# A change to a kernel

A Trainium2 kernel in Tile for eight cores. Each change is traced through the code before it is run; then its result is given, and at the end why.

## The inputs

From the reference program:

~~~python
D_MODEL = 1024
BATCH = 1
SEQ = 128
DEPTH = 2
DEC_BATCH = 1
DEC_SEQ = 1024
PAST_LEN = 128
GRID_W = 64
HEAD_DIM = 64
N_ATT_HEADS = 4
ATT_WIDTH = N_ATT_HEADS * 2 * HEAD_DIM
N_FOURIER_GROUPS = 4
FOURIER_GROUP_DIM = 64
FOURIER_WIDTH = N_FOURIER_GROUPS * FOURIER_GROUP_DIM
N_GMLP_HEADS = 4
GMLP_HEAD_DIM = 64
GMLP_WIDTH = N_GMLP_HEADS * GMLP_HEAD_DIM
CHUNK = 128
MIX_WIDTH = ATT_WIDTH + FOURIER_WIDTH + GMLP_WIDTH
IN_WIDTH = 4 * ATT_WIDTH + 2 * FOURIER_WIDTH + 3 * GMLP_WIDTH
ROPE_THETA = 10000.0
DEEPNORM_ALPHA = (2.0 * DEPTH) ** 0.25
DEEPNORM_BETA = (8.0 * DEPTH) ** -0.25
LN_EPS = 1e-5
RMS_EPS = 1e-5
BLOCK_Q = 128
kernel_name = 'hybrid_diffattn_fnet_gmlp_flow_step'
_drawn_inputs = setup_float32
def setup_float32(seed: int = 0) -> dict:
    key = jax.random.key(0)
    ks = jax.random.split(key, 20)
    f32 = jnp.float32
    def nrm(k, shape, s):
        return jax.random.normal(k, shape, f32) * s
    return {
        'x_prompt': nrm(ks[0], (BATCH, SEQ, D_MODEL), 1.0),
        'x_sample': nrm(ks[1], (DEC_BATCH, DEC_SEQ, D_MODEL), 1.0),
        'c': nrm(ks[2], (DEC_BATCH, D_MODEL), 1.0),
        'cache_k': nrm(ks[3], (DEC_BATCH, DEPTH, N_ATT_HEADS, PAST_LEN, 2 * HEAD_DIM), 1.0),
        'cache_v': nrm(ks[4], (DEC_BATCH, DEPTH, N_ATT_HEADS, PAST_LEN, 2 * HEAD_DIM), 1.0),
        'c_ctx': nrm(ks[5], (D_MODEL,), 1.0),
        'w_ada': nrm(ks[6], (DEPTH, D_MODEL, 3 * D_MODEL), D_MODEL ** -0.5),
        'b_ada': nrm(ks[7], (DEPTH, 3 * D_MODEL), 0.02),
        'w_in': nrm(ks[8], (DEPTH, D_MODEL, IN_WIDTH), D_MODEL ** -0.5),
        'w_out': nrm(ks[9], (DEPTH, MIX_WIDTH, D_MODEL), DEEPNORM_BETA * MIX_WIDTH ** -0.5),
        'lam_q1': nrm(ks[10], (DEPTH, HEAD_DIM), 0.1),
        'lam_k1': nrm(ks[11], (DEPTH, HEAD_DIM), 0.1),
        'lam_q2': nrm(ks[12], (DEPTH, HEAD_DIM), 0.1),
        'lam_k2': nrm(ks[13], (DEPTH, HEAD_DIM), 0.1),
        'subln_w': 1.0 + nrm(ks[14], (DEPTH, 2 * HEAD_DIM), 0.02),
        'fourier_w': nrm(ks[15], (DEPTH, N_FOURIER_GROUPS, FOURIER_GROUP_DIM, FOURIER_GROUP_DIM), FOURIER_GROUP_DIM ** -0.5),
        'gmlp_ws': nrm(ks[16], (DEPTH, N_GMLP_HEADS, CHUNK, CHUNK), CHUNK ** -0.5),
        'gmlp_bs': nrm(ks[17], (DEPTH, N_GMLP_HEADS, CHUNK), 0.02),
        'ln_g': 1.0 + nrm(ks[18], (DEPTH, D_MODEL), 0.02),
        'ln_b': nrm(ks[19], (DEPTH, D_MODEL), 0.02),
    }
def setup_float32(seed=0):
    import zlib
    import numpy as np
    out = dict(_drawn_inputs(seed))
    spreads = {}
    factors = {'cache_k': 6.319,
     'cache_v': 5.984,
     'lam_q1': 8.0,
     'lam_k1': 8.0,
     'lam_q2': 5.034,
     'lam_k2': 4.164,
     'subln_w': 8.0,
     'gmlp_bs': 8.0}
    for name, (base, spread) in spreads.items():
        noise = np.random.default_rng([zlib.crc32(name.encode()), seed]).standard_normal(out[name].shape)
        drawn = base * np.exp(spread * noise) if base else spread * noise
        out[name] = __import__('jax').numpy.asarray(drawn.astype(out[name].dtype))
    for name, factor in factors.items():
        out[name] = (out[name] * factor).astype(out[name].dtype)
    return out
def setup_inputs():
    return {k: jnp.asarray(v).astype(jnp.bfloat16) for k, v in setup_float32(0).items()}
~~~

## The kernel

This version passes the check below. Parts that the changes do not touch are left out, as marked.

~~~python
import math
import numpy as np
import ml_dtypes
import concourse.bass as bass
from concourse import mybir
from concourse.replica_groups import get_cc_xor_peer_info
BF = mybir.dt.bfloat16
F32 = mybir.dt.float32
I32 = mybir.dt.int32
ALU = mybir.AluOpType
ACTF = mybir.ActivationFunctionType
AX = mybir.AxisListType
G8 = [list(range(8))]
SH = ("core_a", "core_b", "hbm")
R = 144
# ... lines 16 to 24 left out
def _consts():
# ... lines 26 to 35 left out
    per = np.zeros((8, 128, 288 + 2048), np.float64)
# ... lines 37 to 56 left out
def op(bank=None, after=(), since=None, cols=None, **alts):
    if "P" in alts and cols is None:
        cols = alts["P"] * 2400.0
    return bank, after, since, alts, cols
class Streams:
# ... lines 62 to 67 left out
    def reset(self, phase=0.0, prio={}):
        self.t = dict.fromkeys("PAVG", 0.0)
        self.ev = {}
        self.streams = []
        self.cur = 0.0
        self.owner = {}
        self.prio = prio
        self.phase = phase
        self.cols = {-1: 3100.0, -2: 3100.0}
        self.bank = dict.fromkeys(("z0", "z1") + self.GROUPS["S0"] + self.GROUPS["S1"], 0.0)
# ... lines 78 to 93 left out
    def spawn(self, gen, name):
        r = next(gen, None)
        if r is not None:
            self.streams.append([gen, self.prio.get(name, 0.0), self.cur, r, name])
    def done(self, name):
        self.ev[name] = self.cur
    def free(self, tile):
        for k in self.owner.pop(id(tile))[0]:
            self.bank[k] = self.cur
    def start(self, ready, after, since):
        ts = [self.ev.get(a) if not isinstance(a, float) else a for a in after]
# ... lines 105 to 114 left out
    def run(self):
        while self.streams:
            best = None
            for i, (g, prio, ready, (kind, after, since, alts, cols), name) in enumerate(self.streams):
                t0 = self.start(ready, after, since)
# ... lines 120 to 122 left out
                if kind:
# ... lines 124 to 126 left out
                    t0, ks = max(t0, f[0]), f[1]
# ... lines 128 to 133 left out
            _, i, e, b, d, ks = best
            st = self.streams[i]
            since, cols = st[3][2], st[3][4]
# ... lines 137 to 153 left out
def kernel(tc, ins, outs):
    nc = tc.nc
    V, S, T, P, Y = nc.vector, nc.scalar, nc.tensor, nc.gpsimd, nc.sync
# ... lines 157 to 159 left out
    with tc.sbuf_pool(name="w", bufs=1) as W, tc.sbuf_pool(name="a", bufs=1) as A, \
# ... lines 161 to 169 left out
        def shaped(a, shape, dt=F32):
            n = math.prod(shape[1:])
            a = (a if dt == F32 else a.bitcast(dt))[0:shape[0], 0:n]
            if len(shape) == 3:
                return a.rearrange("p (a b) -> p a b", a=shape[1])
            if len(shape) == 4:
                return a.rearrange("p (a b c) -> p a b c", a=shape[1], b=shape[2])
            return a
        def zt(shape=None, dt=F32):
            turn[0] ^= 1
            return shaped(bank("z%d" % turn[0]), shape or [128, 512], dt)
        def st():
            turn[1] ^= 1
            return bank("S%d" % turn[1])
        Q = Streams(bank)
        ET = mybir.EngineType
        with tc.manual_schedule(engines={ET.PE, ET.Activation, ET.DVE, ET.SP}):
# ... lines 187 to 227 left out
                t = W.tile([128, 8, 1024], BF, name=f"wout{l}", tag="wout")
# ... lines 229 to 234 left out
            per = W.tile([128, 288 + 2048], BF, name="per")
            per_src = d_per[bass.ds(pid, 1), :, :].rearrange("a p c -> (a p) c")
            ident = com[:, 0:128]
            perm = com[:, 128:256]
            cosT = per[:, 0:128]
            sinT = per[:, 128:256]
# ... lines 241 to 273 left out
            def bm(t, n):
                return t.unsqueeze(1).to_broadcast([t.shape[0], n, t.shape[1]])
# ... lines 276 to 318 left out
            def gather(dst, src, stream, pattern="R p f -> S p R f"):
                with tc.collective(replica_groups=G8, shared_outs=[dst], sems=1, stream=stream) as cc:
                    (recv,) = cc.sems
                    cc.remote_dma_broadcast_einops(dst, src, remote_sem=recv, repeat=pattern)
                    cc.wait_inc(recv, 16, acquire=[dst])
# ... lines 324 to 339 left out
            ld(per[:, 0:288], per_src[:, 0:288], m0i)
            load_win(0, "v", 1024, 512, after=m0i)
            load_win(0, "q", 0, 512)
            v2 = A.tile([34, 128], BF, name="v2")
            P.dma_start(out=v2[0:16, :], in_=ins["ln_g"][:, :].rearrange("l (a b) -> (l a) b", b=128))
            P.dma_start(out=v2[16:32, :], in_=ins["ln_b"][:, :].rearrange("l (a b) -> (l a) b", b=128))
            P.dma_start(out=v2[32:34, :], in_=ins["subln_w"][:, :])
            lamt = A.tile([2, 4, 64], BF, name="lamt")
            for i, n in enumerate(["lam_q1", "lam_k1", "lam_q2", "lam_k2"]):
                P.dma_start(out=lamt[:, i, :], in_=ins[n][:, :])
            ck = A.tile([128, 2, 4, 128], BF, name="ck")
            cv = W.tile([128, 2, 4, 128], BF, name="cv")
            gw = A.tile([128, 2, 4, 128], BF, name="gw")
            wf = A.tile([128, 2, 2, 128], BF, name="wf")
            V.memset(wf[:], 0.0)
            bsT = W.tile([128, 2, 2, R], BF, name="bsT")
            bsf = A.tile([128, 2, 2, 128], BF, name="bsf")
            def load_cache(l):
                ld(out=ck[:, l], in_=ins["cache_k"][0, l].rearrange("h k d -> k h d"))
                ld(out=cv[:, l], in_=ins["cache_v"][0, l].rearrange("h k d -> k h d"))
            load_cache(0)
            def load_small(l):
                ld(out=gw[:, l], in_=ins["gmlp_ws"][l].rearrange("h p q -> p h q"))
                for half in range(2):
                    ld(
                        out=wf[half * 64:half * 64 + 64, l, :, half * 64:half * 64 + 64],
# ... lines 366 to 368 left out
                        in_=ins["gmlp_bs"][l].rearrange("(p h) q -> h p q", h=2)[half].unsqueeze(0).to_broadcast([64, 2, 128]))
            def load_lnp(l):
                g_ = W.tile([128, 1024], BF, name=f"gR{l}", tag="gR")
                b_ = W.tile([128, 1024], BF, name=f"bR{l}", tag="bR")
                ld(out=g_[:], in_=ins["ln_g"][l:l + 1, :].to_broadcast([128, 1024]))
# ... lines 374 to 402 stand in the diff
            lam_init = [0.8 - 0.6 * math.exp(-0.3 * l) for l in range(2)]
            ckT = W.tile([128, 2, 4, 128], BF, name="ckT")
            wsT = W.tile([128, 2, 4, 128], BF, name="wsT")
# ... lines 406 to 415 stand in the diff
                    T.transpose(pp[:, h, :], src[:, h, :], ident)
                (copy or V.tensor_copy)(dst, pp[:])
            qcp = W.tile([128, 4, 32], BF, name="qcp")
            V.memset(qcp[:], 0.0)
            idL = W.tile([128, 2, 128], BF, name="idL")
            qp = W.tile([128, 2, 4, 128], BF, name="qp")
            V.memset(qp[:], 0.0)
            for l in range(2):
# ... lines 424 to 428 left out
                hT = B.tile([128, 8, R], BF, tag="hT", name="hT")
                V.tensor_mul(nc0[:], nc0[:], bl(s1[:, :, 1], 16))
                V.tensor_add(hT[:, :, 128:R], nc0[:], bl(mg[:, 0:8, 1], 16))
                npb = [zt([128, 4, 128], BF) for _ in range(2)]
                for k in range(8):
                    T.transpose(npb[k % 2][:, k // 2, :], nrm[:, k * 128:(k + 1) * 128], ident)
                for k in range(8):
                    src = npb[k % 2][:, k // 2, :]
                    if k % 2 == 0:
                        V.tensor_scalar(hT[:, k, 0:128], src, s1[:, k, 0:1], mg[:, k, 0:1], ALU.mult, ALU.add)
                    else:
                        S.activation(hT[:, k, 0:128], src, ACTF.Identity, bias=mg[:, k, 0:1], scale=s1[:, k, 0:1])
                def proj(ps_ap, wt, col):
                    for k in range(8):
                        T.matmul(ps_ap, wt[:, k, col:col + 128], hT[:, k, :], start=(k == 0), stop=(k == 7))
                def rowproj(ps_ap, wt, c0, n):
                    for k in range(8):
                        T.matmul(ps_ap, hT[:, k, 0:128], wt[:, k, c0:c0 + n], start=(k == 0), stop=(k == 7))
                def ctxproj(ps_ap, wt, col):
                    for k in range(8):
# ... lines 449 to 506 stand in the diff
                    load_win(0, "g", 1536, 512)
                    ld(per[:, 288:], per_src[:, 288:])
                    load_small(0)
                    load_wout(0)
                    gR, bR = load_lnp(0)
                    load_wada(1)
                    for nme, c0, n in (("k", 512, 512), ("v", 1024, 512)):
                        load_win(1, nme, c0, n)
                    load_cache(1)
                    load_small(1)
                    load_win(1, "q", 0, 512)
# ... lines 518 to 547 stand in the diff
                        if a is None:
                            e = yield op(A=.3, V=.36)
                            CP[e](uT[:], z)
                            Q.free(z_)
                            Q.done("u")
                            continue
                        yield op(V=.37)
                        zs = B.tile([128, 2, R], F32, tag={"a": "zsa", "b": "zsb", "c": "ksb", "d": "pk"}[tag], name="zs")
                        V.tensor_scalar_max(zs[:], z, -80.0)
                        Q.free(z_)
                        yield op(A=.34)
                        e = B.tile([128, 2, R], F32, tag={"a": "tha", "b": "thb", "c": "qsb", "d": "pv"}[tag], name="th")
                        S.activation(e[:], zs[:], ACTF.Exp, scale=-1.0)
                        yield op(A=.34)
                        S.activation(e[:], e[:], ACTF.Ln, bias=1.0)
                        yield op(A=.34)
                        S.activation(e[:], e[:], ACTF.Exp, scale=-1.0)
                        g = yield op(V=.38, G=.75)
                        EG[g].tensor_tensor(sg[:, a:a + 2, :], zs[:], e[:], ALU.mult)
# ... lines 567 to 573 stand in the diff
                    yield op(V=1.27)
                    ng = B.tile([128, 1], F32, tag="ls_g", name="ng", bufs=8)
                    V.tensor_reduce(ng[:], s[:, 0:1152], axis=AX.X, op=ALU.max, negate=True)
                    yield op(A=1.2, after=[("aT", 0, j0) for j0 in (0, 5) if h == 3])
                    pe = B.tile([128, 1152], BF, tag="ls_p%d%d" % (h % 3, m), name="pe")
                    sm = B.tile([128, 1], F32, tag="ls_m", name="sm", bufs=8)
                    S.activation(pe[:], s[:, 0:1152], ACTF.Exp, bias=ng[:, 0:1], accum_out=sm[:])
                    probs[h, m] = (pe, sm)
                    Q.free(s)
                    Q.done(("p", h, m))
                def flip(h, aT, j0, n):
                    tp = yield op("z", P=.055 * n)
                    tb = tp.bitcast(BF)
                    for j in range(n):
                        T.transpose(tb[:, 128 * j:128 * j + 128], probs[h, 1][0][:, (j0 + j) * 128:(j0 + j + 1) * 128], ident)
                    e = yield op(A=.055 + .106 * n, V=.065 + .067 * n)
                    CP[e](aT[:, j0:j0 + n, :], tb[:, 0:128 * n].rearrange("p (a b) -> p a b", a=n))
                    Q.free(tp)
                    Q.done(("aT", h, j0))
                def weights(s0, s1_, tag, bufs):
# ... lines 594 to 598 left out
                    V.tensor_scalar(d[:], idL[:, l, :], s0[:, 0:1], r1[:, 0:1], ALU.mult, ALU.mult)
                    return d
                def rms(o_ps, s0, tag, bufs):
                    e_ = B.tile([128, 1], F32, tag=tag + "_e", name="e_", bufs=bufs)
                    P.tensor_scalar(e_[:], s0[:], s0[:, 0:1], 128.0 * EPS, ALU.mult, ALU.mult)
# ... lines 604 to 606 left out
                    S.activation(junk[:], o_ps, ACTF.Square, accum_out=ss[:])
                    yield op(A=.19)
                    S.activation(ss[:], ss[:], ACTF.Ln, bias=e_[:, 0:1])
                    yield op(A=.10)
                    S.activation(ss[:], ss[:], ACTF.Exp, scale=-0.5)
                    return ss
                def values(h):
# ... lines 614 to 620 stand in the diff
                    pa, pb = probs[h, 0][0], probs[h, 1][0]
                    yield op(V=.4)
                    V.tensor_scalar_mul(pb[:], pb[:], s1_[:, 0:1])
                    e = yield op(V=.67, G=3.05)
                    EG[e].tensor_tensor(pb[:], pa[:], pb[:], ALU.add)
                    aT = B.tile([128, 9, 128], BF, tag="aT%d" % (h % 2), name="aT")
                    for j0, n in ((0, 5), (5, 4)):
                        Q.spawn(flip(h, aT, j0, n), "flip%d" % h)
                    tp = yield op("z", P=.55, after=[("aT", h, j0) for j0 in (0, 5)] + ["vall"])
                    o = tp[:, 0:128]
                    for j in range(9):
                        rhs = vall[:, j, 128 * h:128 * h + 128] if j < 8 else cv[:, l, h, :]
                        T.matmul(o, aT[:, j, :], rhs, start=(j == 0), stop=(j == 8))
                    Q.done(("av", h))
                    rs = yield from rms(o, s0, "lr", 4)
# ... lines 636 to 638 left out
                    Q.free(tp)
                    tp = yield op("z", P=.06, after=[("sg", h // 2 * 2)])
                    ob = tp.bitcast(BF)[:, 0:128]
                    T.transpose(ob, osb[:], ident)
                    yield op(V=.2)
                    V.scalar_tensor_tensor(mT[:, h, 0:128], ob, subs[:, l:l + 1], sg[:, h, 0:128], ALU.mult, ALU.mult)
                    Q.free(tp)
                    Q.done(("mT", h))
                kcf = B.tile([128, 4, 8, 16], BF, tag="kcf", name="kcf")
# ... lines 648 to 650 left out
                def tr4(src, dst):
                    z_ = yield op("z", P=.3)
                    z = shaped(z_, [128, 4, 128], BF)
                    for t in range(4):
                        T.transpose(z[:, t, :], src[:, t].rearrange("p r i -> p (r i)") if len(src.shape) == 4 else src[:, t], ident)
                    e = yield op(A=.48, V=.35)
                    CP[e](dst, z)
                    Q.free(z_)
                def norm_cols(src, out):
                    t0 = Q.cur
                    yield op(A=.16)
                    hi = B.tile([128, 8, 16], BF, tag="chi", name="chi")
                    S.copy(hi[:], src)
                    yield op(since=t0, G=.38)
                    sq = B.tile([128, 8, 16], BF, tag="csq", name="csq")
                    P.tensor_tensor(sq[:], src, src, ALU.mult)
                    z_ = yield op("z", P=.2, cols=256.0)
                    ps = shaped(z_, [128, 2, 16])
# ... lines 669 to 674 left out
                    Q.free(z_)
                    yield op(G=.16)
                    v_ = B.tile([128, 16], F32, tag="cv_", name="cv_")
                    P.tensor_tensor(v_[:], m[:, 0, :], m[:, 0, :], ALU.mult)
                    yield op(G=.16)
                    P.tensor_tensor(v_[:], m[:, 1, :], v_[:], ALU.subtract)
                    t0 = Q.cur
                    yield op(A=.19)
                    rs = B.tile([128, 16], F32, tag="crs", name="crs")
                    S.activation(rs[:], v_[:], ACTF.Ln, bias=epsT[:, 0:1])
                    yield op(A=.1)
                    S.activation(rs[:], rs[:], ACTF.Exp, scale=-0.5)
                    yield op(since=t0, G=.38)
                    t = B.tile([128, 8, 16], F32, tag="ct", name="ct")
                    P.tensor_tensor(t[:], src, bm(m[:, 0, :], 8), ALU.subtract)
                    yield op(G=.38)
                    P.tensor_tensor(t[:], t[:], bm(rs[:], 8), ALU.mult)
# ... lines 692 to 699 stand in the diff
                    xa = B.tile([128, 8, 16], F32, tag="xa", name="xa")
                    P.tensor_scalar(xa[:], xc[:], ALPHA, 0.0, ALU.mult, ALU.add)
                    pr = []
                    for m in range(2):
                        z = yield op("z", P=.3)
                        ms = slice(64 * m, 64 * m + 64)
                        for h in range(4):
                            T.matmul(z[32 * h:32 * h + 32, 0:128], qcp[ms, h, :],
                                     kcf[ms, h].rearrange("p r i -> p (r i)"), start=True, stop=True,
# ... lines 709 to 711 left out
                        V.tensor_reduce(ng[:], z[:, 0:128], axis=AX.X, op=ALU.max, negate=True)
# ... lines 713 to 715 left out
                        S.activation(pe[:], z[:, 0:128], ACTF.Exp, bias=ng[:, 0:1], accum_out=sm[:])
                        Q.free(z)
                        pr.append((pe, sm))
                    (p0, s0), (p1, s1_) = pr
                    d = yield from weights(s0, s1_, "cw", 1)
                    b3 = yield op("z", P=.12, after=["vc"])
                    T.matmul(b3[:, 0:128], p0[:], ident, start=True, stop=False)
# ... lines 723 to 725 left out
                    CP[e](aTc[:], b3[:, 0:128])
# ... lines 727 to 730 left out
                    rs = yield from rms(b3[:, 128:256], s0, "cr", 1)
# ... lines 732 to 734 left out
                    Q.free(b3)
                    b3 = yield op("z", P=.06, after=[("sg", 0), ("sg", 2)])
# ... lines 737 to 778 left out
                def context_kv():
# ... lines 780 to 786 left out
                def split_rows():
                    yield op(G=.55, after=["fall"])
                    zf_ = B.tile([128, 4, 8, 16], BF, tag="zfc", name="zfc")
                    P.tensor_copy(zf_[:], fall[:, :, 256:320].rearrange("p r (t i) -> p t r i", t=4))
                    z_ = yield op("z", P=.3)
                    zp = shaped(z_, [128, 512], BF)
                    for t in range(4):
                        T.transpose(zp[:, 128 * t:128 * t + 128], zf_[:, t].rearrange("p r i -> p (r i)"), ident)
                    yield op(A=.27)
                    S.copy(vm[:, 4:8, :].rearrange("p a b -> p (a b)"), zp[:, 256:512])
                    Q.done("vm")
                    yield op(A=.27)
                    S.copy(fc[:], zp[:, 0:256])
                    Q.free(z_)
                    Q.done("fc")
                def fourier():
                    s = yield op("z", P=1.75, after=["fall", "per"])
                    for b in range(2):
                        for j in range(8):
                            T.matmul(s[:, 256 * b:256 * b + 256], fall[:, j, 128 * b:128 * b + 128],
                                     per[:, 288 + 256 * j:544 + 256 * j], start=(j == 0), stop=(j == 7))
                    yield op(A=.48)
                    zf = B.tile([128, 2, 2, R], BF, tag="zf", name="zf")
                    S.copy(zf[:, :, :, 0:128], s[:, 0:512].rearrange("p (a b c) -> p a b c", a=2, b=2))
                    Q.free(s)
                    s2 = yield op("z", P=.1, after=["fc", "cw", ("sg", 4)])
                    for b in range(2):
                        T.matmul(s2[:, 32 * b:32 * b + 32], fc[:, 128 * b:128 * b + 128], per[:, 256:288], start=True, stop=True)
                    yield op(V=.13)
                    V.tensor_copy(zf[:, :, :, 128:R], s2[:, 0:64].rearrange("p (a b c) -> p a b c", a=2, b=2))
                    yield op(P=.3)
                    fp = s2[:, 64:64 + 2 * R].rearrange("p (a b) -> p a b", a=2)
                    for b in range(2):
                        for j in range(2):
                            T.matmul(fp[:, b, :], cw[:, l, b, j, :], zf[:, b, j, :], start=(j == 0), stop=(j == 1))
                    yield op(V=.37)
                    V.tensor_mul(mT[:, 4:6, :], fp, sg[:, 4:6, :])
# ... lines 824 to 835 stand in the diff
                    yield op(V=.07)
                    V.tensor_scalar_mul(vs[:], vs[:], 1.0 / 64)
                    t0 = Q.cur
                    yield op(V=.07)
                    vt = B.tile([128, 8], F32, tag="vt", name="vt")
                    V.tensor_mul(vt[:], vs[:], vs[:])
                    yield op(V=.07)
                    V.scalar_tensor_tensor(vt[:], vq[:], 1.0 / 64, vt[:], ALU.mult, ALU.subtract)
                    yield op(A=.19)
                    S.activation(vt[:], vt[:], ACTF.Ln, bias=epsT[:, 0:1])
                    yield op(A=.1)
                    S.activation(vt[:], vt[:], ACTF.Exp, scale=-0.5)
                    vn = B.tile([128, 8, 64], BF, tag="vn", name="vn")
                    vd = B.tile([128, 8, 64], F32, tag="rq2", name="vd")
                    e = yield op(since=t0, V=.6, G=1.0)
                    EG[e].tensor_tensor(vd[:], vm[:], bl(vs[:], 64), ALU.subtract)
                    e = yield op(V=.6, G=1.0)
                    EG[e].tensor_tensor(vn[:], vd[:], bl(vt[:], 64), ALU.mult)
                    z_ = yield op("z", P=.5, after=["ws", "bs"])
                    sp = shaped(z_, [128, 2, R])
                    for h in range(4):
                        o = sp[64 * (h % 2):64 * (h % 2) + 64, h // 2, :]
                        T.matmul(o[:, 0:128], vn[:, h, :], wsT[:, l, h, :], start=True, stop=True)
                        T.matmul(o[:, 128:R], vn[:, 4 + h, :], wsTo[:, l, h, :], start=True, stop=True)
                    yield op(V=.37)
                    gt_ = B.tile([128, 2, R], BF, tag="gt_", name="gt_")
                    V.tensor_add(gt_[:], sp, bsT[:, l])
                    Q.free(z_)
                    e = yield op(V=.2, G=.75, after=["u"])
                    EG[e].tensor_tensor(gt_[:], gt_[:], uT[:], ALU.mult)
                    e = yield op(V=.2, G=.75, after=[("sg", 6)])
                    EG[e].tensor_tensor(mT[:, 6:8, :], gt_[:], sg[:, 6:8, :], ALU.mult)
# ... lines 868 to 874 stand in the diff
                        gp = yield op("z", P=.22)
                        T.matmul(gp[:], ones1[:], gd[:, 4 * i:4 * i + 4, :], start=True, stop=True)
                        e = yield op(A=.48, V=.6)
                        CP[e](gB[:, 512 * i:512 * i + 512], gp[:])
                        Q.free(gp)
                    Q.done("gB")
                def params_b():
                    yield op(V=.0, after=["small"])
                    yield from tr4(gw[:, l], wsT[:, l])
                    yield op(A=.12)
                    S.copy(wsTo[:, l], wsT[:, l, :, bass.ds(pidp * 16, 16)])
                    Q.done("ws")
                    yield op(A=.27)
                    S.copy(bsT[:, l, :, 0:128], bsf[:, l])
                    yield op(A=.1)
                    S.copy(bsT[:, l, :, 128:R], bsf[:, l, :, bass.ds(pidp * 16, 16)])
                    Q.done("bs")
                    z_ = yield op("z", P=.3)
                    pp = shaped(z_, [128, 2, 2, 128])
                    for pr in range(2):
                        for j in range(2):
                            T.matmul(pp[:, pr, j, :], com[:, 256 + j * 128:384 + j * 128], wf[:, l, pr, :], start=True, stop=True)
                    e = yield op(A=.48, V=.6)
                    CP[e](cw[:, l], pp)
                    Q.free(z_)
                    Q.done("cw")
                def tail():
                    s = yield op("S", P=1.75, after=["mixf", "mixg", "wout"] + [("p", h, m) for h in range(4) for m in range(2)])
# ... lines 903 to 905 left out
                    for h in range(3):
                        yield op(P=.45, after=[("mT", h)])
# ... lines 908 to 911 left out
                    ts = []
# ... lines 913 to 918 left out
                    sl = [slice(0, 512), slice(512, 1024)]
# ... lines 920 to 934 left out
                    t0 = Q.cur
# ... lines 936 to 951 left out
                    if l == 0:
                        bs = B.tile([128, 2, 6], F32, tag="ln128_b", name="ln128b")
                        for i in range(2):
                            yield op(since=ts[i], V=.6)
                            V.bn_stats(bs[:, i, :], xn[:, sl[i]])
# ... lines 957 to 961 left out
                        S.activation(rs[:], mv[:, 1:2], ACTF.Ln, bias=epsT[:, 0:1])
                        yield op(A=.1)
                        S.activation(rs[:], rs[:], ACTF.Exp, scale=-0.5)
                        n = B.tile([128, 1024], BF, tag="nrm128", name="nrm")
                        t0 = Q.cur
                        for i in range(2):
                            yield op(since=t0, V=.25)
                            V.tensor_scalar(n[:, sl[i]], xn[:, sl[i]], mv[:, 0:1], rs[:, 0:1], ALU.subtract, ALU.mult)
                        xrn.append(n)
                        Q.done("end")
                def keep_warm():
                    while "end" not in Q.ev:
                        z = yield op("z", P=.22)
                        if "end" not in Q.ev:
                            T.matmul(z, onesk[:], wz[:], start=True, stop=True)
                        Q.free(z)
                def prep_next():
                    z_ = yield op("z", P=.3, cols=50.0, after=["wada1"])
                    mp = shaped(z_, [128, 3, 2])
# ... lines 981 to 986 left out
                    Q.free(z_)
                    gather(modg[1][:], m1[:].rearrange("p a b -> p (a b)"), "m")
                def prep_keys():
                    yield op(V=.0, after=["ck1"])
                    yield from tr4(ck[:, 1], ckT[:, 1])
# ... lines 992 to 997 stand in the diff
                for h in range(4):
                    Q.spawn(values(h), "values%d" % h)
                for job in (("wgf", w["gf"], 0, 4, "a"), ("wu", w["u"], 0, None, "a"), ("wg", w["g"], 0, 0, "c"),
                            ("wgm", w["gm"], 0, 6, "b"), ("wg", w["g"], 256, 2, "d")):
                    Q.spawn(gates(job), "gate%s" % job[3])
                for g_ in (context(xc, l == 1), context_kv(), split_rows(), fourier(), gmlp(), gate_row(), params_b(), tail(), keep_warm()) + ((prep_next(), prep_keys()) if l == 0 else ()):
                    Q.spawn(g_, g_.__name__)
# ... lines 1005 to 1011 left out
            xs_all = W.tile([128, 8, 1024], BF, name="xs_all", tag="wkv")
# ... lines 1013 to 1027 left out
~~~

## The check

Each version is built for the chip and then run in the instruction-level simulator with its race detector on. The run must end, and the outputs must be finite and agree with the reference within bounds. A version can fail by a data race, a semaphore race, a deadlock, NaN or inf, wrong values, a read of memory that it has not written, or a refusal by the build. The simulator fills memory that was never written with NaN and refuses most reads of bytes that still belong to an earlier tile. Tile gives a tile its slot at its first write; tiles of one tag take their slots in the order in which the code first writes them, while other ready work may be reordered; a deadlock over slots is found when the kernel is built.

## Change 1, to the kernel above

~~~diff
--- before.py
+++ after.py
@@ -374,29 +374,6 @@
                 ld(out=b_[:], in_=ins["ln_b"][l:l + 1, :].to_broadcast([128, 1024]))
                 return g_, b_
             RL = (("f", 2048), ("m", 2816), ("gf", 2304), ("u", 2560), ("gm", 3072))
-            def params_phases():
-                v2p = zt([128, 34], BF)
-                T.transpose(v2p[:], v2[:], ident[0:34, 0:34])
-                V.tensor_copy(v2T[:], v2p[:])
-                ones2 = A.tile([2, 128], F32, name="ones2")
-                V.memset(ones2[:], 1.0)
-                lp = A.tile([2, 2, 64], F32, name="lp")
-                V.tensor_mul(lp[:], lamt[:, 0::2, :], lamt[:, 1::2, :])
-                ls = A.tile([2, 2], F32, name="ls")
-                V.reduce_sum(ls[:], lp[:], axis=AX.X)
-                S.activation(ls[:], ls[:], ACTF.Exp)
-                yield
-                nl = A.tile([2, 1], F32, name="nl")
-                V.tensor_sub(nl[:], ls[:, 1:2], ls[:, 0:1])
-                i2 = A.tile([2, 2], F32, name="i2")
-                V.tensor_scalar_mul(i2[:], ident[0:2, 0:2], nl[:, 0:1])
-                yield
-                nlp = zt([128, 2])
-                T.matmul(nlp[:], ones2[:], i2[:], start=True, stop=True)
-                for l in range(2):
-                    V.tensor_scalar_add(nlam[:, l:l + 1], nlp[:, l:l + 1], -lam_init[l])
-                    V.tensor_scalar_mul(idL[:, l, :], ident, nlam[:, l:l + 1])
-                    V.tensor_scalar_mul(subs[:, l:l + 1], v2T[:, 32 + l:33 + l], (1.0 - lam_init[l]) * math.sqrt(128.0))
             v2T = A.tile([128, 34], F32, name="v2T")
             nlam = W.tile([128, 2], F32, name="nlam")
             subs = W.tile([128, 2], F32, name="subs")
@@ -406,10 +383,11 @@
             wsTo = W.tile([128, 2, 4, 16], BF, name="wsTo")
             cw = W.tile([128, 2, 2, 2, 128], BF, name="cw")
             pidp = S.partition_id()
-            TIMES = [dict(kall=0., vall=1.5, fall=9.5, per=11., small=15.3, wout=21.5, wada1=26., ck1=32., wgf=0., wu=0., wgm=4.5, wg=8.2),
-                     dict(kall=0., vall=3., fall=6.5, per=0., small=0., wout=0., wgf=0., wu=0., wgm=0., wg=0.)]
-            PRIO = [dict(context=-2.41, context_kv=-2.04, flip0=-2.57, flip1=-2.36, flip2=-2.39, flip3=-2.17, fourier=-2.39, gate0=-2.39, gate2=-1.75, gate4=-2.36, gate6=-2.06, gateNone=-2.58, gate_row=-2.39, gmlp=-2.39, keep_warm=0.25, params_b=-2.39, prep_keys=-1.56, prep_next=0.0, scores0=-2.75, scores1=-2.39, scores2=-2.39, scores3=-2.1, split_rows=-2.39, tail=-2.31, values0=-2.34, values1=-2.39, values2=-2.39, values3=-2.39),
-                    dict(context=-0.48, context_kv=-0.41, flip0=-1.15, flip1=-0.48, flip2=-1.18, flip3=-0.39, fourier=-0.48, gate0=-0.23, gate2=-0.48, gate4=-0.48, gate6=-0.48, gateNone=0.0, gate_row=-0.34, gmlp=-0.48, keep_warm=0.6, params_b=-0.81, scores0=-0.62, scores1=-0.48, scores2=-0.48, scores3=-0.48, split_rows=-0.49, tail=-0.47, values0=-0.48, values1=-0.6, values2=-0.48, values3=-0.63)]
+            TIMES = [dict(wk=0., wv=2., wq=5.3, ckl=6.7, v2=3., wf=8.7, wm=10.3, wgf=15.2, wu=16.8, wgm=21.6, wg=24.8, per=28.1, small=32.4,
+                          wout=38.6, wada1=43., ck1=49.),
+                     dict(wk=0., wv=0., wq=0., wf=0., wm=0., ck0=0., par=0., per=0., small=0., wout=0., wgf=0., wu=0., wgm=0., wg=0.)]
+            PRIO = [dict(k_proj=-4.0, k_send=-4.0, q_proj=-3.5, v_proj=-3.4, f_proj=-3.0, params0=-3., keys0=-3., context=-2.41, context_kv=-2.04, flip0=-2.57, flip1=-2.36, flip2=-2.39, flip3=-2.17, fourier=-2.39, gate0=-2.39, gate2=-1.75, gate4=-2.36, gate6=-2.06, gateNone=-2.58, gate_row=-2.39, gmlp=-2.39, keep_warm=0.25, params_b=-2.39, prep_keys=-1.56, prep_next=0.0, scores0=-2.75, scores1=-2.39, scores2=-2.39, scores3=-2.1, split_rows=-2.39, tail=-2.31, values0=-2.34, values1=-2.39, values2=-2.39, values3=-2.39),
+                    dict(k_proj=-4.0, k_send=-4.0, q_proj=-3.5, v_proj=-3.4, f_proj=-3.0, context=-0.48, context_kv=-0.41, flip0=-1.15, flip1=-0.48, flip2=-1.18, flip3=-0.39, fourier=-0.48, gate0=-0.23, gate2=-0.48, gate4=-0.48, gate6=-0.48, gateNone=0.0, gate_row=-0.34, gmlp=-0.48, keep_warm=0.6, params_b=-0.81, scores0=-0.62, scores1=-0.48, scores2=-0.48, scores3=-0.48, split_rows=-0.49, tail=-0.47, values0=-0.48, values1=-0.6, values2=-0.48, values3=-0.63)]
             def trans4(src, dst, copy=None):
                 pp = zt([128, 4, 128], BF)
                 for h in range(4):
@@ -449,58 +427,146 @@
                         T.matmul(ps_ap, wt[:, k, col:col + 128], hT[:, k, 128:R], start=(k == 0), stop=(k == 7))
                 def two(s, i):
                     return s[:, 512 * i:512 * i + 288].rearrange("p (a b) -> p a b", a=2)
+                Q.reset((.5, 0.)[l], PRIO[l])
                 pk = B.tile([128, 576], BF, tag="pk", name="pk")
-                pp = params_phases() if l == 0 else iter(())
-                s = st()
-                for h in range(4):
-                    proj(two(s, h // 2)[:, h % 2, :], w["k"], h * 128)
+                pv = B.tile([128, 576], BF, tag="pv", name="pv")
+                pf = B.tile([128, 320], BF, tag="pf", name="pf")
+                vm = B.tile([128, 8, 64], BF, tag="vm", name="vm")
                 ksb = B.tile([128, 4, R], BF, tag="ksb", name="ksb")
                 t1 = B.tile([128, 4, 128], BF, tag="rk1", name="rk1")
                 t2 = B.tile([128, 4, 128], BF, tag="rk2", name="rk2")
-                for i in range(2):
-                    S.copy(ksb[:, 2 * i:2 * i + 2, :], two(s, i))
-                sw = [zt([128, 2, 128]) for _ in range(2)]
-                for i in range(2):
-                    sl = slice(2 * i, 2 * i + 2)
-                    T.matmul(sw[i][:], perm, ksb[:, sl, 0:128], start=True, stop=True)
-                    V.tensor_mul(t1[:, sl], ksb[:, sl, 0:128], bm(cosT, 2))
-                    V.tensor_mul(t2[:, sl], sw[i][:], bm(sinT, 2))
-                    V.tensor_add(pk[:, 256 * i:256 * i + 256].rearrange("p (a b) -> p a b", a=2), t1[:, sl], t2[:, sl])
-                S.copy(pk[:, 512:576].rearrange("p (a b) -> p a b", a=4), ksb[:, :, 128:R])
-                kall = W.tile([128, 8, 576], BF, name="kall", tag="kall")
-                gather(kall[:], pk[:], "k")
-                if l == 0:
-                    pass
-                next(pp, None)
-                pv = B.tile([128, 576], BF, tag="pv", name="pv")
-                s = st()
-                rowproj(s[:, 0:512], w["v"], 0, 512)
-                for t in range(4):
-                    ctxproj(s[:, 512 + 16 * t:528 + 16 * t], w["v"], t * 128)
-                S.copy(pv[:, 0:512], s[:, 0:512])
-                V.tensor_copy(pv[:, 512:576], s[:, 512:576])
-                vall = W.tile([128, 8, 576], BF, name="vall", tag="vall")
-                gather(vall[:], pv[:], "v")
-                next(pp, None)
-                s = st()
-                for h in range(4):
-                    proj(two(s, h // 2)[:, h % 2, :], w["q"], h * 128)
                 qsb = B.tile([128, 4, R], BF, tag="qsb", name="qsb")
                 q1 = B.tile([128, 4, 128], F32, tag="rq1", name="rq1")
                 q2 = B.tile([128, 4, 128], F32, tag="rq2", name="rq2")
-                for i in range(2):
-                    S.activation(qsb[:, 2 * i:2 * i + 2, :], two(s, i), ACTF.Copy, scale=0.125)
-                sw = [zt([128, 2, 128]) for _ in range(2)]
-                for i in range(2):
+                kall = W.tile([128, 8, 576], BF, name="kall", tag="kall")
+                vall = W.tile([128, 8, 576], BF, name="vall", tag="vall")
+                fall = W.tile([128, 8, 320], BF, name="fall", tag="fall")
+                def k_proj(i):
+                    z_ = yield op("z", P=1.0, after=["wk"])
+                    z = shaped(z_, [128, 2, R])
                     sl = slice(2 * i, 2 * i + 2)
-                    T.matmul(sw[i][:], perm, qsb[:, sl, 0:128], start=True, stop=True)
-                    V.scalar_tensor_tensor(q1[:, sl, :], two(s, i)[:, :, 0:128], 0.125, bm(cosT, 2), ALU.mult, ALU.mult)
-                    V.tensor_mul(q2[:, sl], sw[i][:], bm(sinT, 2))
+                    for j in range(2):
+                        proj(z[:, j, :], w["k"], (2 * i + j) * 128)
+                    yield op(A=.3)
+                    S.copy(ksb[:, sl, :], z)
+                    Q.free(z_)
+                    t0 = Q.cur
+                    sw_ = yield op("z", P=.12)
+                    sw = shaped(sw_, [128, 2, 128])
+                    T.matmul(sw, perm, ksb[:, sl, 0:128], start=True, stop=True)
+                    ts = Q.cur
+                    yield op(since=t0, V=.2)
+                    V.tensor_mul(t1[:, sl], ksb[:, sl, 0:128], bm(cosT, 2))
+                    yield op(since=ts, V=.34)
+                    V.tensor_mul(t2[:, sl], sw, bm(sinT, 2))
+                    Q.free(sw_)
+                    yield op(V=.2)
+                    V.tensor_add(pk[:, 256 * i:256 * i + 256].rearrange("p (a b) -> p a b", a=2), t1[:, sl], t2[:, sl])
+                    Q.done(("k", i))
+                def k_send():
+                    yield op(A=.15, after=[("k", 0), ("k", 1)])
+                    S.copy(pk[:, 512:576].rearrange("p (a b) -> p a b", a=4), ksb[:, :, 128:R])
+                    gather(kall[:], pk[:], "k")
+                    Q.ev["kall"] = Q.cur + (8., 6.)[l]
+                def q_proj(i):
+                    z_ = yield op("z", P=1.0, after=["wq"])
+                    z = shaped(z_, [128, 2, R])
+                    sl = slice(2 * i, 2 * i + 2)
+                    for j in range(2):
+                        proj(z[:, j, :], w["q"], (2 * i + j) * 128)
+                    t0 = Q.cur
+                    yield op(A=.3)
+                    S.activation(qsb[:, sl, :], z, ACTF.Copy, scale=0.125)
+                    sw_ = yield op("z", P=.12)
+                    sw = shaped(sw_, [128, 2, 128])
+                    T.matmul(sw, perm, qsb[:, sl, 0:128], start=True, stop=True)
+                    ts = Q.cur
+                    yield op(since=t0, V=.34)
+                    V.scalar_tensor_tensor(q1[:, sl, :], z[:, :, 0:128], 0.125, bm(cosT, 2), ALU.mult, ALU.mult)
+                    Q.free(z_)
+                    yield op(since=ts, V=.34)
+                    V.tensor_mul(q2[:, sl], sw, bm(sinT, 2))
+                    Q.free(sw_)
+                    t0 = Q.cur
                     for m in range(2):
                         ms = slice(64 * m, 64 * m + 64)
-                        V.tensor_add(qp[ms, m, sl], q1[ms, sl], q2[ms, sl])
-                next(pp, None)
-                P.tensor_copy(qcp[:, :, 0:16], qsb[:, :, 128:R])
+                        e = yield op(since=t0, V=.34)
+                        EG[e].tensor_tensor(qp[ms, m, sl], q1[ms, sl], q2[ms, sl], ALU.add)
+                    Q.done(("q", i))
+                def v_proj():
+                    z = yield op("z", P=1.75, after=["wv"])
+                    rowproj(z[:, 0:512], w["v"], 0, 512)
+                    t0 = Q.cur
+                    z2 = yield op("z", P=.45, cols=512.)
+                    for t in range(4):
+                        ctxproj(z2[:, 16 * t:16 * t + 16], w["v"], t * 128)
+                    yield op(since=t0, A=.48)
+                    S.copy(pv[:, 0:512], z)
+                    Q.free(z)
+                    yield op(V=.13)
+                    V.tensor_copy(pv[:, 512:576], z2[:, 0:64])
+                    Q.free(z2)
+                    gather(vall[:], pv[:], "v")
+                    Q.ev["vall"] = Q.cur + (10., 6.)[l]
+                def f_proj():
+                    z = yield op("z", P=1.8, after=["wf", "wm"])
+                    rowproj(z[:, 0:256], w["f"], 0, 256)
+                    rowproj(z[:, 256:512], w["m"], 0, 256)
+                    t0 = Q.cur
+                    z2 = yield op("z", P=.45, cols=512.)
+                    for t in range(4):
+                        wt = w["f"] if t < 2 else w["m"]
+                        ctxproj(z2[:, 16 * t:16 * t + 16], wt, (t % 2) * 128)
+                    yield op(since=t0, A=.27)
+                    S.copy(pf[:, 0:256], z[:, 0:256])
+                    yield op(V=.13)
+                    V.tensor_copy(pf[:, 256:320], z2[:, 0:64])
+                    Q.free(z2)
+                    gather(fall[:], pf[:], "f")
+                    Q.ev["fall"] = Q.cur + (10., 7.)[l]
+                    yield op(A=.27)
+                    S.copy(vm[:, 0:4, :].rearrange("p a b -> p (a b)"), z[:, 256:512])
+                    Q.free(z)
+                    Q.done("fvm")
+                def params0():
+                    z_ = yield op("z", P=.06, cols=34., after=["v2"])
+                    v2p = shaped(z_, [128, 34], BF)
+                    T.transpose(v2p, v2[:], ident[0:34, 0:34])
+                    yield op(V=.1)
+                    V.tensor_copy(v2T[:], v2p)
+                    Q.free(z_)
+                    yield op(V=.07)
+                    ones2 = A.tile([2, 128], F32, name="ones2")
+                    V.memset(ones2[:], 1.0)
+                    yield op(V=.15)
+                    lp = A.tile([2, 2, 64], F32, name="lp")
+                    V.tensor_mul(lp[:], lamt[:, 0::2, :], lamt[:, 1::2, :])
+                    yield op(V=.15)
+                    ls = A.tile([2, 2], F32, name="ls")
+                    V.reduce_sum(ls[:], lp[:], axis=AX.X)
+                    yield op(A=.2)
+                    S.activation(ls[:], ls[:], ACTF.Exp)
+                    yield op(V=.07)
+                    nl = A.tile([2, 1], F32, name="nl")
+                    V.tensor_sub(nl[:], ls[:, 1:2], ls[:, 0:1])
+                    yield op(V=.07)
+                    i2 = A.tile([2, 2], F32, name="i2")
+                    V.tensor_scalar_mul(i2[:], ident[0:2, 0:2], nl[:, 0:1])
+                    z_ = yield op("z", P=.06, cols=10.)
+                    T.matmul(z_[:, 0:2], ones2[:], i2[:], start=True, stop=True)
+                    for l_ in range(2):
+                        yield op(V=.07)
+                        V.tensor_scalar_add(nlam[:, l_:l_ + 1], z_[:, l_:l_ + 1], -lam_init[l_])
+                        yield op(V=.22)
+                        V.tensor_scalar_mul(idL[:, l_, :], ident, nlam[:, l_:l_ + 1])
+                        yield op(V=.07)
+                        V.tensor_scalar_mul(subs[:, l_:l_ + 1], v2T[:, 32 + l_:33 + l_], (1.0 - lam_init[l_]) * math.sqrt(128.0))
+                    Q.free(z_)
+                    Q.done("par")
+                def keys0():
+                    yield op(V=.0, after=["ckl"])
+                    yield from tr4(ck[:, 0], ckT[:, 0])
+                    Q.done("ck0")
                 if l == 0:
                     for nme, c0 in RL:
                         load_win(0, nme, c0, 256)
@@ -518,30 +584,15 @@
                     for nme, c0 in RL:
                         load_win(1, nme, c0, 256)
                     load_win(1, "g", 1536, 512)
-                    trans4(ck[:, 0], ckT[:, 0])
-                pf = B.tile([128, 320], BF, tag="pf", name="pf")
-                vm = B.tile([128, 8, 64], BF, tag="vm", name="vm")
-                s = st()
-                rowproj(s[:, 0:256], w["f"], 0, 256)
-                rowproj(s[:, 512:768], w["m"], 0, 256)
-                for t in range(4):
-                    wt = w["f"] if t < 2 else w["m"]
-                    ctxproj(s[:, 1024 + 16 * t:1040 + 16 * t], wt, (t % 2) * 128)
-                S.copy(pf[:, 0:256], s[:, 0:256])
-                V.tensor_copy(pf[:, 256:320], s[:, 1024:1088])
-                S.copy(vm[:, 0:4, :].rearrange("p a b -> p (a b)"), s[:, 512:768])
-                fall = W.tile([128, 8, 320], BF, name="fall", tag="fall")
-                gather(fall[:], pf[:], "f")
                 sg = B.tile([128, 8, R], BF, tag="sg", name="sg")
                 uT = B.tile([128, 2, R], BF, tag="uT", name="uT")
                 mT = B.tile([128, 8, R], BF, tag="mT", name="mT")
                 gB = B.tile([128, 1024], BF, tag="gB", name="gB")
                 CP = {"A": S.copy, "V": V.tensor_copy, "G": P.tensor_copy}
                 EG = {"V": V, "G": P}
-                Q.reset((.5, 0.)[l], PRIO[l])
                 def gates(*jobs):
                     for name, wt, c0, a, tag in jobs:
-                        z_ = yield op("z", P=1.0, after=[name])
+                        z_ = yield op("z", P=1.0, after=[name] + {"c": ["kall", "qcp"], "d": ["kall", "vall"]}.get(tag, []))
                         z = shaped(z_, [128, 2, R])
                         for t in range(2):
                             proj(z[:, t, :], wt, c0 + t * 128)
@@ -567,7 +618,7 @@
                         Q.done(("sg", a))
                 probs = {}
                 def scores(h, m):
-                    s = yield op("S", P=.52, after=["kall"])
+                    s = yield op("S", P=.52, after=["kall", "ck0", ("q", h // 2)])
                     T.matmul(s[:, 1024:1152], qp[:, m, h, :], ckT[:, l, h, :], start=True, stop=True)
                     for j in range(2):
                         T.matmul(s[:, 512 * j:512 * j + 512], qp[:, m, h, :], kall[:, 4 * j:4 * j + 4, 128 * h:128 * h + 128], start=True, stop=True)
@@ -614,7 +665,7 @@
                     yield op(V=.0, after=[("p", h, 0), ("p", h, 1)] + [("av", h - 2)] * (h > 1))
                     s0 = probs[h, 0][1]
                     s1_ = probs[h, 1][1]
-                    yield op(V=.08)
+                    yield op(V=.08, after=["par"])
                     V.reciprocal(s1_[:], s1_[:])
                     yield op(V=.07)
                     V.tensor_scalar(s1_[:], s1_[:], s0[:, 0:1], nlam[:, l:l + 1], ALU.mult, ALU.mult)
@@ -692,8 +743,11 @@
                     out.append(t)
                 xcn = []
                 def context(xc, last):
-                    yield op(V=.35, G=.55, after=["kall"])
-                    V.tensor_copy(kcf[:], kall[:, :, 512:576].rearrange("p r (t i) -> p t r i", t=4))
+                    yield op(G=.18, after=[("q", 0), ("q", 1)])
+                    P.tensor_copy(qcp[:, :, 0:16], qsb[:, :, 128:R])
+                    Q.done("qcp")
+                    e = yield op(V=.22, G=.55, after=["kall", "par"])
+                    CP[e](kcf[:], kall[:, :, 512:576].rearrange("p r (t i) -> p t r i", t=4))
                     yield op(G=.55, after=["vall"])
                     P.tensor_copy(zcf[:], vall[:, :, 512:576].rearrange("p r (t i) -> p t r i", t=4))
                     Q.done("zcf")
@@ -824,12 +878,12 @@
                     Q.free(s2)
                     Q.done("mixf")
                 def gmlp():
-                    yield op(A=.5, after=["vm"])
+                    yield op(A=.5, after=["vm", "fvm", ("q", 0), ("q", 1)])
                     vsq = B.tile([128, 8, 64], F32, tag="rq2", name="vsq")
                     S.activation(vsq[:], vm[:], ACTF.Square)
                     vs = B.tile([128, 8], F32, tag="vs", name="vs")
                     vq = B.tile([128, 8], F32, tag="vq", name="vq")
-                    yield op(since=Q.ev["vm"], V=.6)
+                    yield op(since=max(Q.ev[k] for k in ("vm", "fvm", ("q", 0), ("q", 1))), V=.6)
                     V.reduce_sum(vs[:], vm[:], axis=AX.X)
                     yield op(V=.6)
                     V.reduce_sum(vq[:], vsq[:], axis=AX.X)
@@ -868,7 +922,7 @@
                     Q.done("mixg")
                 def gate_row():
                     gd = B.tile([128, 8, 128], BF, tag="rq1", name="gd")
-                    yield op(G=2.8)
+                    yield op(G=2.8, after=[("q", 0), ("q", 1)])
                     for k in range(8):
                         P.tensor_scalar(gd[:, k, :], ident, mg[:, 16 + k, 0:1], 1.0, ALU.mult, ALU.mult)
                     for i in range(2):
@@ -992,6 +1046,10 @@
                 xrn = []
                 for name, t in TIMES[l].items():
                     Q.ev[name] = t
+                for i in range(2):
+                    Q.spawn(k_proj(i), "k_proj")
+                for g_ in (k_send(), q_proj(0), q_proj(1), v_proj(), f_proj()) + ((params0(), keys0()) if l == 0 else ()):
+                    Q.spawn(g_, g_.__name__)
                 for h in range(4):
                     for m in range(2):
                         Q.spawn(scores(h, m), "scores%d" % h)
~~~

### Trace

1. The hunks, in order.
 - Hunk 1 deletes `params_phases`.
 - Hunk 2 drops `kall`, `vall` and `fall` from `TIMES`.
 - Hunk 3 moves `Q.reset` up and turns the K, Q, V and F projections, the parameters and the cached keys into generators on "z" banks. Tags: `pk`, `pv`, `pf`, `vm`, `ksb`, `qsb`, `rk1`, `rk2`, `rq1`, `rq2`, `kall`, `vall`, `fall`.
 - Hunk 4 deletes the inline F projection and the cached-key `trans4`, and adds events to `gates`.
 - Hunks 5 to 9 add events to `scores`, `values`, `context`, `gmlp` and `gate_row`.
 - Hunk 10 spawns the new streams.

2. Does every awaited name get set? In layer 0, `wk`, `wv`, `wq`, `wf`, `wm`, `v2`, `ckl`, `per`, `small`, `wout`, `wada1`, `ck1` and the gate names come from `TIMES[0]`. `ck0` comes from `keys0`, `par` from `params0`, and `kall`, `vall` and `fall` from assignments after the gathers. In layer 1, `ck0=0.` and `par=0.` stand in `TIMES[1]`; `params0` and `keys0` are not spawned there. `qcp`, `fvm`, `("k", i)` and `("q", i)` are set in both layers. `Q.reset` clears `ev` before the `TIMES` loop, and the loop precedes the spawns. No name is orphaned.

3. Names used early: `spawn` runs each generator only to its first yield. `EG` and `CP` are assigned before the spawns, and `tr4` is defined by then too. No remaining printed line calls `next(pp, None)`.

4. K path. `k_proj(0)` covers heads 0 and 1, `k_proj(1)` heads 2 and 3. `z` is [128,2,144] fp32, 288 columns or 1152 bytes, within one 2 KiB bank. The two accumulation groups in it run one after the other: each finishes its eight matmuls before the next `start=True`, so the bits cleared for the second do not hurt the first's data. The Trainium skill's PSUM page says that only bits are cleared. `sw` takes 256 columns. `pk[:, 0:256]` and `pk[:, 256:512]` are written before `Q.done(("k", i))`; `pk[:, 512:576]` by `k_send`, after both. The gather follows, so all 576 columns have a writer first.

5. Q path. The bank `z` is read by `S.activation`, then by `V.scalar_tensor_tensor`, and freed after that. Each vector instruction has one PSUM input. The final add may run on `P`, with `q1`, `q2` and `qp` all in SBUF and the same partitions `ms`, so it is legal there. `scores(h, m)` waits for `("q", h // 2)`: h=0,1 use i=0, and h=2,3 use i=1. Both match the slices.

6. V and F. `z[:, 0:512]` fills one bank exactly. `z2` takes 64 columns in four consecutive closed groups. In F the columns 0:256 and 256:512 form two consecutive closed groups. `pf` holds f in 0:256, context f and m in 256:320, as the deleted code had. `vm[:, 0:4]` is written before `fvm`, and `gmlp` waits for both `vm` and `fvm`. The values agree.

7. Nested banks: `q_proj`, `v_proj` and `f_proj` ask for a second "z" while holding one. Can four holders starve? At most four first banks and four second banks are needed, eight in all. `self.bank` lists `z0`, `z1` and the individual members of the `S0` and `S1` groups, which suggests that "z" may take any of them. If only `z0` and `z1` served, two Q streams could block the Python scheduler. The choosing lines 124 to 126 are left out, so this remains a residual risk, not a finding.

8. Shared tags, the main ordering concern.
 - Gate "c" puts `zs` in `ksb` and `e` in `qsb`. The last reader of `ksb` is in `k_send`, before `kall` is set. The last reader of `qsb` is the `P.tensor_copy` into `qcp`, before `qcp` is set. The gate awaits both names.
 - Gate "d" uses `pk` and `pv`; the gathers that read them are emitted before `kall` and `vall` are set, and both are awaited.
 - `gd` uses `rq1` and `vsq` uses `rq2`; both wait for `("q", 0)` and `("q", 1)`, after the last adds.
 Every later tile's first write therefore stands after the old tile's last access, and no slot cycle arises here.

9. Parameters. `nlam` is now written inside a stream. `values` reads it only after `yield op(V=.08, after=["par"])`; `subs` is read later in the same stream. `idL` is read through `weights` in `context`, which passes `after=["kall", "par"]`. The transpose writes [128,34] bf16, 34 elements, an even run from the bank start. Layer 1 reuses the layer 0 results. No read precedes its writer.

10. Keys. `tr4(ck[:, 0], ckT[:, 0])` writes all four heads before `ck0`, and `scores` awaits it. In layer 1, `ckT[:, 1]` comes from `prep_keys` in layer 0, as before.

11. Loads: `load_win(1, ...)` is now emitted before layer 0's K, V and Q projections read their weights. Could a shared slot cycle? If a layer 1 weight shares a slot, that SP load waits for a layer 0 projection. Those projections need `hT` and layer 0 loads, which stand ahead on SP. The layer 0 loads `g`, `per`, `small`, `wout` and `RL` also come first. Later SP loads serve `ck1` and layer 1, whose users follow the projections on PE. No cycle appears if the gathers do not sit behind these loads on SP. The bodies of `load_win` and `ld` are left out, and the printed `gather` does not name its queue. A separate check: `w["f"]` was already read after `load_win(1, "f", ...)` in the earlier version, so the dictionary is kept per layer.

12. Gathers: all cores run the same deterministic emission, so the order of K, V and F is the same on each. The dropped estimates are replaced after the gather call, so no read of `kall`, `vall` or `fall` can be emitted ahead of its gather; `cc.wait_inc(recv, 16, acquire=[dst])` then orders the actual data.

13. The remaining numeric changes: `qcp[:, :, 0:16]` comes from `qsb[:, :, 128:R]`, 16 columns, after both Q streams. The tail of `qcp` stays zero from its memset. `since=max(Q.ev[k] ...)` is evaluated only once all four events exist.

14. Weighing: no certain fault was found. The riskiest new access is gate "c" overwriting `ksb` and `qsb`, closed by `{"c": ["kall", "qcp"], "d": ["kall", "vall"]}`. What remains is a possible slot stall through unprinted lines, which would be a deadlock, or a bank stall in the Python scheduler. The forecast is that the version passes.

Verdict before the run: it passes the check (chance of passing: 75 in 100).

### Result

The version passed the check.

## Why change 1 passed

A near version deadlocked:

~~~text
concourse.bass_interp.DeadlockException: Deadlock detected!
Tile rq1_303 (needed by I-471, InstTensorScalarPtr from kernel.py::485) is waiting for a slot of tag 'rq1' (without tag= or offset=, a tile's tag is its name) of pool 't' (bufs=1); all of that tag's slots are held by gd_372.
Tile kall_1312 (needed by I-1392, InstRemoteDMABroadcastHostgenTriggerAnt from kernel.py::320) is waiting for a slot of tag 'kall' (without tag= or offset=, a tile's tag is its name) of pool 'w' (bufs=1); all of that tag's slots are held by kall_305.
[cut]
~~~

From that version to this one:

~~~diff
--- before.py
+++ after.py
@@ -593,5 +593,5 @@
                 def gates(*jobs):
                     for name, wt, c0, a, tag in jobs:
-                        z_ = yield op("z", P=1.0, after=[name])
+                        z_ = yield op("z", P=1.0, after=[name] + {"c": ["kall", "qcp"], "d": ["kall", "vall"]}.get(tag, []))
                         z = shaped(z_, [128, 2, R])
                         for t in range(2):
@@ -746,4 +746,5 @@
                     yield op(G=.18, after=[("q", 0), ("q", 1)])
                     P.tensor_copy(qcp[:, :, 0:16], qsb[:, :, 128:R])
+                    Q.done("qcp")
                     e = yield op(V=.22, G=.55, after=["kall", "par"])
                     CP[e](kcf[:], kall[:, :, 512:576].rearrange("p r (t i) -> p t r i", t=4))
@@ -878,10 +879,10 @@
                     Q.done("mixf")
                 def gmlp():
-                    yield op(A=.5, after=["vm", "fvm"])
+                    yield op(A=.5, after=["vm", "fvm", ("q", 0), ("q", 1)])
                     vsq = B.tile([128, 8, 64], F32, tag="rq2", name="vsq")
                     S.activation(vsq[:], vm[:], ACTF.Square)
                     vs = B.tile([128, 8], F32, tag="vs", name="vs")
                     vq = B.tile([128, 8], F32, tag="vq", name="vq")
-                    yield op(since=max(Q.ev["vm"], Q.ev["fvm"]), V=.6)
+                    yield op(since=max(Q.ev[k] for k in ("vm", "fvm", ("q", 0), ("q", 1))), V=.6)
                     V.reduce_sum(vs[:], vm[:], axis=AX.X)
                     yield op(V=.6)
@@ -922,5 +923,5 @@
                 def gate_row():
                     gd = B.tile([128, 8, 128], BF, tag="rq1", name="gd")
-                    yield op(G=2.8)
+                    yield op(G=2.8, after=[("q", 0), ("q", 1)])
                     for k in range(8):
                         P.tensor_scalar(gd[:, k, :], ident, mg[:, 16 + k, 0:1], 1.0, ALU.mult, ALU.mult)
~~~

The place most likely to break is the slot of tag `rq1`. `q1`, named `rq1`, is now first written inside `q_proj`, which waits for `wq` (5.3 in layer 0), while `gd` in `gate_row` uses the same tag in a pool with `bufs=1`. Tile gives a slot at the first write, in code order. `yield op(G=2.8, after=[("q", 0), ("q", 1)])` lets `gd` be written only after both streams have emitted their last reads of `q1`.

The near version had `yield op(G=2.8)`, which has nothing to wait for, so Pool could be given `gd` first. Its message says exactly that: `rq1_303` waits for a slot of tag `rq1`, and "all of that tag's slots are held by gd_372". Why `gd_372` could not be released is cut off. Likely its matmuls into `gp` stood on PE behind Q work that needed `rq1_303`. The wait of `kall_1312` on `kall_305` is likely a consequence: layer 1's gather waiting for layer 0's readers.

Before the change, the inline Q code wrote and read `q1` ahead of every stream, which protected `gd`'s unguarded `op(G=2.8)`. The deciding rule, slots taken at first write, is Tile's as given with the check; the message names the pair. Tile found the cycle while building, so the near version gave no program.

On a chip. No chip run of this version is shown, and a pass in the simulator leaves that open.

The trace in hindsight. The forecast was right. Step 8 decided it: it paired `gd` with `rq1` and named the waits on `("q", 0)` and `("q", 1)`, the pair that the near version's message shows. One remark of step 5 is false, though harmless: the final add cannot run on `P`, since `yield op(since=t0, V=.34)` offers only `V`. Step 7 leaves the bank choice open because its lines are left out, and step 11 assumes how `load_win`, `ld` and the gather queue work. The pass settles both doubts for this build: neither the "z" banks nor the early layer 1 loads produced a deadlock. It does not show how the left-out lines choose.

To carry over. When straight-line code becomes scheduled streams, list each tag that a moved tile shares in a one-slot pool, and check that the other tile's first write waits for the moved tile's last reader to be emitted.
